# A change to a kernel

A Trainium2 kernel in Tile. Each change is traced through the code before it is run; then its result is given, and at the end why.

## The inputs

From the reference program:

~~~python
D_MODEL = 2048
BATCH = 1
SEQ = 256
DEPTH = 2
N_EVEN = (DEPTH + 1) // 2
N_ODD = DEPTH // 2
DN_ALPHA = (2.0 * DEPTH) ** 0.25
DN_BETA = (8.0 * DEPTH) ** -0.25
LN_EPS = 1e-5
CS_BLOCK = 128
POOL_WIDTH = D_MODEL // 2
POOL_WINDOWS = (2, 4, 8, 16)
POOL_GROUPS = len(POOL_WINDOWS)
POOL_GROUP_DIM = POOL_WIDTH // POOL_GROUPS
SB_HEADS = 8
SB_HEAD_DIM = (D_MODEL - POOL_WIDTH) // SB_HEADS
SB_WIDTH = SB_HEADS * SB_HEAD_DIM
SB_BLOCK = 128
EVEN_IN = POOL_WIDTH + 3 * SB_WIDTH
EVEN_MIX = POOL_WIDTH + SB_WIDTH
SGU_WIDTH = D_MODEL
SGU_GROUPS = 8
SGU_GROUP_DIM = SGU_WIDTH // SGU_GROUPS
SGU_CHUNK = 128
ODD_IN = 2 * SGU_WIDTH
FFN_DIM = 5632
N_EXPERTS = 8
TOP_K = 2
EXPERT_DIM = 1408
kernel_name = 'hybrid_pool_stickbreak_sgu_moe_deepnorm'
_first_inputs = setup_inputs
_narrow_inputs = setup_inputs
~~~

The reference program's inputs, by name, type and shape:

~~~text
x: float32 [1, 256, 2048]
even_w_in: float32 [1, 2048, 4096]
even_pool_w: float32 [1, 4, 256, 256]
even_pool_scale: float32 [1, 1024]
even_w_out: float32 [1, 2048, 2048]
even_ln1_g: float32 [1, 2048]
even_ln1_b: float32 [1, 2048]
even_ffn_w_gu: float32 [1, 2048, 11264]
even_ffn_w_down: float32 [1, 5632, 2048]
even_ln2_g: float32 [1, 2048]
even_ln2_b: float32 [1, 2048]
odd_w_in: float32 [1, 2048, 4096]
odd_sgu_ln_g: float32 [1, 2048]
odd_sgu_ln_b: float32 [1, 2048]
odd_sgu_w: float32 [1, 8, 128, 128]
odd_sgu_b: float32 [1, 8, 128]
odd_w_out: float32 [1, 2048, 2048]
odd_ln1_g: float32 [1, 2048]
odd_ln1_b: float32 [1, 2048]
odd_router: float32 [1, 2048, 8]
odd_moe_w_gu: float32 [1, 8, 2048, 2816]
odd_moe_w_down: float32 [1, 8, 1408, 2048]
odd_ln2_g: float32 [1, 2048]
odd_ln2_b: float32 [1, 2048]
~~~

## The kernel

This version passes the check below.

~~~python
import math
from contextlib import ExitStack
from functools import partial
import numpy as np
import concourse.bass as bass
import concourse.tile as tile
from concourse import mybir
F32 = mybir.dt.float32
F32R = mybir.dt.float32r
BF16 = mybir.dt.bfloat16
I32 = mybir.dt.int32
AF = mybir.ActivationFunctionType
ALU = mybir.AluOpType
AX = mybir.AxisListType
P = 128
D = 2048
KC = D // P
NT = 2
CB = 512
NCB = D // CB
WINDOWS = (2, 4, 8, 16)
NEXP = 8
FF_BLOCKS = 5632 // CB
EXP_W = (512, 512, 384)
EXP_KC = 1408 // P
ALPHA = 4.0 ** 0.25
EPS = 1e-5
PIECE = 4
HALF = 2
RSQRT_MAGIC = float(0x5F3759DF)
C_IDENT = 0
C_LT = 128
C_ONE = 256
C_IOTA1 = 384
C_IOTA8 = 512
C_MAIN = 520
C_NSUF = C_MAIN
C_NONE = C_NSUF + 128
C_NEG = C_NONE + 128
C_BAND = C_NEG + 128
C_ALL = C_BAND + 4 * 384
def make_consts():
    c = np.zeros((P, C_ALL), np.float32)
    i = np.arange(P)
    c[:, C_IDENT:C_IDENT + P] = np.eye(P)
    c[:, C_NSUF:C_NSUF + P] = np.where(i[:, None] >= i[None, :], -1.0, 0.0)
    c[:, C_NONE:C_NONE + P] = -1.0
    c[:, C_NEG:C_NEG + P] = np.where(i[:, None] >= i[None, :], -1e30, 0.0)
    c[:, C_LT:C_LT + P] = i[:, None] < i[None, :]
    c[:, C_ONE:C_ONE + P] = 1.0
    c[:, C_IOTA1:C_IOTA1 + P] = i[None, :] + 1
    c[:, C_IOTA8:C_IOTA8 + NEXP] = np.arange(NEXP)[None, :] - NEXP
    pos = np.arange(2 * P)
    for g, w in enumerate(WINDOWS):
        cnt = np.minimum(pos + 1, w).astype(np.float32)
        s, t = pos[:, None], pos[None, :]
        m = np.where((s <= t) & (s > t - w), np.float32(1.0) / cnt[None, :], np.float32(0.0))
        m = (m - np.eye(2 * P, dtype=np.float32)).astype(np.float32)
        o = C_BAND + g * 384
        c[:, o:o + 256] = m[:P]
        c[:, o + 256:o + 384] = m[P:, P:]
    return c
class Trunk:
    def __init__(self, ctx, tc, i, out):
        self.ctx, self.tc, self.nc, self.i, self.out = ctx, tc, tc.nc, i, out
    def pool(self, name, bufs=1, side=None, space=None):
        kw = {} if space is None else {"space": space}
        return self.tc.tile_pool(name=name, bufs=bufs, side=side, **kw)
    def acc(self):
        return self.pacc.tile([P, CB], F32, tag="acc", name="acc")
    def ps(self):
        return self.pps.tile([P, CB], F32, tag="ps", name="ps")
    def unit(self, name, dt=F32R, shape=None):
        return self.punit.tile(shape or [P, 8, P], dt, tag="unit", name=name)
    def after(self, ins, fence):
        if fence is not None:
            self.tc.add_manual_dep(ins.ins, fence.ins.name, mybir.DependencyInfo(
                mybir.DependencyClass.NoSync, mybir.DependencyReason.DATA), reason="order")
    def load(self, src, w=CB):
        nc = self.nc
        fence = self.plan.pop(0) if self.plan else None
        src = src.rearrange("p (k n) -> p k n", n=w)
        kc = src.shape[1]
        raw = self.praw.tile([P, kc, w], F32, tag="raw", name="raw")
        wh = self.pw.tile([P, kc, w], F32R, tag="wh", name="wh")
        wl = self.pw.tile([P, kc, w], F32R, tag="wl", name="wl")
        nc.sync.dma_start(raw, src)
        nc.scalar.copy(wh, raw)
        self.after(nc.vector.tensor_tensor(wl, raw, wh.bitcast(F32), ALU.subtract), fence)
        return wh, wl, kc
    def loads(self, src, w=CB):
        return [self.load(src[kg], w) for kg in range(src.shape[0])]
    def mm3(self, acc, xh, xl, wh, wl, first, last):
        mm = self.nc.tensor.matmul
        mm(acc, xh, wh, start=first, stop=False)
        mm(acc, xh, wl, start=False, stop=False)
        mm(acc, xl, wh, start=False, stop=last)
    def heads_first(self, groups, lhs, t):
        acc, mm = self.acc(), self.nc.tensor.matmul
        n = sum(g[2] for g in groups)
        k0, late = 0, []
        def remainders():
            for k, wl in late:
                mm(acc, lhs(k, t)[0], wl, start=False, stop=k == n - 1)
            late.clear()
        for wh, wl, kc in groups:
            now = []
            for j in range(kc):
                xh, xl = lhs(k0 + j, t)
                mm(acc, xh, wh[:, j, :], start=k0 + j == 0, stop=False)
                mm(acc, xl, wh[:, j, :], start=False, stop=False)
                now.append((k0 + j, wl[:, j, :]))
            remainders()
            late += now
            k0 += kc
        remainders()
        return acc
    def blocks(self, groups, lhs, tiles, w=CB, between=None, at=8):
        accs = {t: self.acc() for t in tiles}
        n = sum(g[2] for g in groups)
        k0 = 0
        for wh, wl, kc in groups:
            for s in range(0, kc, HALF):
                for t in tiles:
                    for j in range(s, min(s + HALF, kc)):
                        k = k0 + j
                        xh, xl = lhs(k, t)
                        self.mm3(accs[t][:, :w], xh, xl, wh[:, j, :], wl[:, j, :], k == 0, k == n - 1)
                self.step_fill()
                if between is not None and k0 + s + HALF >= at:
                    between()
                    between = None
            k0 += kc
        return accs
    def step_fill(self):
        if self.fill:
            stage = self.fill.pop(0)
            if stage is not None:
                stage()
    def block(self, groups, lhs, t, w=CB, between=None, at=8):
        return self.blocks(groups, lhs, [t], w, between, at)[t]
    def split_evac(self, src, hi, lo):
        self.nc.scalar.copy(hi, src)
        return self.nc.vector.tensor_tensor(lo, src, hi.bitcast(F32), ALU.subtract)
    def transpose4(self, src, n=4):
        ps = self.ps()
        for j in range(n):
            self.nc.tensor.transpose(ps[:, j * P:(j + 1) * P], src[:, j * P:(j + 1) * P], self.ident)
        return ps
    def load_gb(self, g, b):
        res = []
        for v in (g, b):
            cols = []
            for half in range(2):
                r = self.unit("gb", F32, [P, 1024])
                self.nc.sync.dma_start(r, v[half * 1024:(half + 1) * 1024].partition_broadcast(P))
                cols += [r[:, :CB], r[:, CB:]]
            res.append(cols)
        return res
    def stats_tile(self):
        return self.psm.tile([P, NCB, 6], F32, tag="stats", name="stats", bufs=4)
    def rstd(self, stats):
        nc, s = self.nc, self.psm
        mv = s.tile([P, 2], F32, tag="mv", name="mv", bufs=4)
        y = s.tile([P, 1], F32, tag="lny", name="lny", bufs=4)
        nc.vector.bn_aggr(mv, stats)
        v = s.tile([P, 1], F32, tag="lnv", name="lnv", bufs=4)
        w = s.tile([P, 1], F32, tag="lnw", name="lnw", bufs=4)
        q = s.tile([P, 1], F32, tag="lnq", name="lnq", bufs=4)
        nc.vector.tensor_scalar(v, mv[:, 1:2], EPS, None, ALU.add)
        nc.vector.tensor_scalar(y.bitcast(I32), v.bitcast(I32), -0.5, RSQRT_MAGIC, ALU.mult, ALU.add)
        nc.vector.tensor_scalar(w, v, -0.5, None, ALU.mult)
        for _ in range(3):
            nc.vector.scalar_tensor_tensor(q, y, w, y, ALU.mult, ALU.mult)
            self.last = nc.vector.scalar_tensor_tensor(y, q, 1.5, y, ALU.add, ALU.mult)
        return mv[:, 0:1], y
    def nmr(self, mean, rstd):
        r = self.psm.tile([P, 1], F32, tag="nmr", name="nmr", bufs=4)
        self.nc.vector.scalar_tensor_tensor(r, mean, -1.0, rstd, ALU.mult, ALU.mult)
        return r
    def ln_apply(self, x, mean, rstd, G, B, out=None):
        v = self.nc.vector
        out = x if out is None else out
        v.scalar_tensor_tensor(out, x, mean, G, ALU.subtract, ALU.mult)
        v.scalar_tensor_tensor(out, out, rstd, B, ALU.mult, ALU.add)
    def add_stats(self, t, n, acc, stats, first):
        nc = self.nc
        hs = self.h[t][:, n * CB:(n + 1) * CB]
        if first:
            nc.vector.scalar_tensor_tensor(hs, hs, ALPHA, acc, ALU.mult, ALU.add)
        else:
            nc.vector.tensor_tensor(hs, hs, acc, ALU.add)
        if stats is not None:
            nc.vector.bn_stats(stats[:, n, :], hs)
    def ln_to_lhs(self, t, stats, which, xT):
        nc = self.nc
        mean, rstd = self.rstd(stats)
        self.plan += [self.last] * (6 if t else 2)
        nmr = self.nmr(mean, rstd) if t else None
        gc, bc = self.lncols[:, 2 * which, :], self.lncols[:, 2 * which + 1, :]
        for half in range(2):
            xh = self.unit("xh")
            xl = self.unit("xl")
            for q in range(2):
                n = half * 2 + q
                hs = self.h[t][:, n * CB:(n + 1) * CB]
                if t:
                    nc.scalar.activation(hs, hs, AF.Identity, bias=nmr, scale=rstd)
                else:
                    nc.vector.tensor_scalar(hs, hs, mean, rstd, ALU.subtract, ALU.mult)
                ps = self.transpose4(hs).rearrange("p (c t) -> p c t", c=4)
                f = self.pln.tile([P, 4, P], F32, tag="lnT", name="lnT")
                for j in range(4):
                    c = n * 4 + j
                    nc.scalar.activation(f[:, j, :], ps[:, j, :], AF.Identity, bias=bc[:, c:c + 1],
                                         scale=gc[:, c:c + 1])
                self.split_evac(f, xh[:, q * 4:q * 4 + 4, :], xl[:, q * 4:q * 4 + 4, :])
            xT[t, half] = (xh, xl)
    def finish_h(self, G, B):
        v = self.nc.vector
        def piece(t, n, fence):
            hs = self.h[t][:, n * CB:(n + 1) * CB]
            self.after(v.tensor_tensor(hs, hs, G[n], ALU.mult), fence)
            v.tensor_tensor(hs, hs, B[n], ALU.add)
        self.todo = [(t, n, piece) for n in range(NCB) for t in range(NT)]
    def flush(self, fence, k=2):
        for _ in range(min(k, len(self.todo))):
            t, n, piece = self.todo.pop(0)
            piece(t, n, fence)
    @staticmethod
    def lhs_of(xT):
        def lhs(k, t):
            xh, xl = xT[t, k // 8]
            return xh[:, k % 8, :], xl[:, k % 8, :]
        return lhs
    def even_mixer(self):
        nc, i = self.nc, self.i
        xT = {}
        first = []
        def load_x(half, parts):
            raws = {}
            for t in range(NT):
                xT[t, half] = (self.unit("x0h"), self.unit("x0l"))
                raws[t] = self.unit("xraw", F32)
            for k in range(0, 8, 8 // parts):
                yield
                ks = slice(k, k + 8 // parts)
                for t in range(NT):
                    raw = raws[t][:, ks, :]
                    nc.sync.dma_start(raw, i["xT"][t, half].rearrange("p (k n) -> p k n", k=8)[:, ks, :])
                    hi, lo = xT[t, half]
                    self.split_evac(raw, hi[:, ks, :], lo[:, ks, :])
        w0 = i["even_w_in"][0]
        for half in range(2):
            xs = load_x(half, 4 if half == 0 else 2)
            next(xs)
            for k in range(8 * half, 8 * half + 8, 2):
                if half == 0 or k % 4 == 0:
                    next(xs, None)
                o = k % PIECE * CB
                if k == 0:
                    first += [self.load(w0[0, :, j * CB:(j + 1) * CB]) for j in range(2)]
                elif half == 0:
                    first.append(self.load(w0[k // PIECE, :, o:o + 2 * CB]))
                elif o == 0:
                    first.append(self.load(w0[k // PIECE]))
            next(xs, None)
        self.load_consts()
        lhs = self.lhs_of(xT)
        with self.pool("att", side="right") as pa:
            self.pa = pa
            self.ca = pa.tile([P, C_ALL - C_MAIN], F32, tag="ca", name="ca", bufs=1)
            self.band = self.ca[:, C_BAND - C_MAIN:]
            self.nsuf = self.ca[:, 0:P]
            self.none = self.ca[:, P:2 * P]
            self.poolw = pa.tile([P, 4, 2, 256], F32, tag="poolw", name="poolw", bufs=1)
            self.pscale = pa.tile([P, 8], F32, tag="pscale", name="pscale", bufs=1)
            self.negm = pa.tile([P, P], BF16, tag="negm", name="negm", bufs=1)
            self.identb = pa.tile([P, P], BF16, tag="identb", name="identb", bufs=1)
            self.mixA = None
            self.mixP = None
            v = {}
            qk = {}
            for n in range(8):
                groups = first if n == 0 else self.loads(i["even_w_in"][n])
                if n == 2:
                    nc.sync.dma_start(self.ca, i["consts"][:, C_MAIN:C_ALL])
                    nc.vector.tensor_copy(self.negm, self.ca[:, 2 * P:3 * P])
                    nc.vector.tensor_copy(self.identb, self.ident)
                    nc.sync.dma_start(self.poolw, i["even_pool_w"].rearrange("p (g c d) -> p g c d", g=4, c=2))
                    nc.sync.dma_start(self.pscale, i["even_pool_scale"])
                if n == 0:
                    for t in range(NT):
                        v[t] = self.unit("v", F32, [P, 1024])
                if 2 <= n < 6:
                    qk[n] = self.unit("qkT", F32, [P, 4, 2 * P])
                if n >= 6:
                    p = {}
                both = self.blocks(groups, lhs, range(NT)) if n == 0 else None
                for t in range(NT):
                    acc = both[t] if n == 0 else self.block(groups, lhs, t)
                    if n < 2:
                        nc.scalar.copy(v[t][:, n * CB:(n + 1) * CB], acc)
                    elif n < 6:
                        tok = pa.tile([P, CB], F32, tag="tok", name="tok", bufs=2)
                        nc.scalar.mul(tok, acc, 1.0 / math.sqrt(P) if n % 2 == 0 else 1.0)
                        ps = self.transpose4(tok).rearrange("p (c t) -> p c t", c=4)
                        nc.vector.tensor_copy(qk[n][:, :, t * P:(t + 1) * P], ps)
                    else:
                        p[t] = pa.tile([P, CB], F32, tag="p", name="p", bufs=3)
                        nc.scalar.copy(p[t], acc)
                        self.fill += self.pool_mixer(n - 6, t, p)
                if n in (3, 5):
                    self.fill += self.attention((n - 3) // 2, qk[n - 1], qk[n], v)
            while self.fill:
                self.step_fill()
        mixA, mixP = self.mixA, self.mixP
        def mlhs(k, t):
            m = mixA if k < 8 else mixP
            return m[t][0][:, k % 8, :], m[t][1][:, k % 8, :]
        return mlhs
    def attention(self, half, qT, kT, v):
        nc, pa = self.nc, self.pa
        if self.mixA is None:
            self.mixA = {t: (self.unit("mAh"), self.unit("mAl")) for t in range(NT)}
        W = 3 * P
        mm = nc.tensor.matmul
        Zs, As = {}, {}
        def scores(hl):
            Z = Zs[hl] = self.ps()
            mm(Z[:, 0:256], kT[:, hl, 0:P], qT[:, hl, :], start=True, stop=False, skip_group_check=True)
            mm(Z[:, 256:W], kT[:, hl, P:], qT[:, hl, P:], start=False, stop=False, skip_group_check=True)
            mm(Z[:, 0:P], self.identb, self.negm, start=False, stop=False, skip_group_check=True)
            mm(Z[:, 256:W], self.identb, self.negm, start=False, stop=False, skip_group_check=True)
            L = As[hl] = pa.tile([P, W], F32, tag="attL", name="attL", bufs=2)
            nc.scalar.activation(L, Z[:, :W], AF.Abs)
            nc.scalar.activation(L, L, AF.Exp, scale=-1.0)
            nc.scalar.activation(L, L, AF.Ln, bias=1.0)
            nc.vector.scalar_tensor_tensor(L, Z[:, :W], 0.0, L, ALU.max, ALU.add)
        def weights(hl):
            Z, L = Zs[hl], As[hl]
            mm(Z[:, :W], self.nsuf, L, start=False, stop=False, skip_group_check=True)
            mm(Z[:, P:256], self.none, L[:, 256:W], start=False, stop=True, skip_group_check=True)
            a = As[hl] = pa.tile([P, W], F32, tag="atta", name="atta", bufs=2)
            nc.scalar.activation(a, Z[:, :W], AF.Exp)
        def values(hl):
            a = As[hl]
            O = self.ps()
            head = half * 4 + hl
            hs = slice(head * P, (head + 1) * P)
            mm(O[:, 0:256], v[0][:, hs], a[:, 0:256], start=True, stop=False, skip_group_check=True)
            mm(O[:, P:256], v[1][:, hs], a[:, 256:W], start=False, stop=True, skip_group_check=True)
            for t in range(NT):
                hi, lo = self.mixA[t]
                self.split_evac(O[:, t * P:(t + 1) * P], hi[:, head, :], lo[:, head, :])
        S = [None if c == "-" else partial({"s": scores, "w": weights, "v": values}[c[0]], int(c[1])) for c in
             "s0 s1 - w0 w1 v0 s2 v1 s3 - w2 w3 v2 v3".split()]
        return S
    def pool_mixer(self, n, t, p):
        nc, pa = self.nc, self.pa
        mm = nc.tensor.matmul
        if self.mixP is None:
            self.mixP = {}
        dTs = {}
        def means(gl):
            bo = (n * 2 + gl) * 384
            ps = self.ps()
            for c in range(2):
                cs = slice(gl * 256 + c * P, gl * 256 + (c + 1) * P)
                o = ps[:, c * P:(c + 1) * P]
                if t == 0:
                    mm(o, p[0][:, cs], self.band[:, bo:bo + P], start=c == 0, stop=True, skip_group_check=True)
                else:
                    mm(o, p[0][:, cs], self.band[:, bo + P:bo + 256], start=c == 0, stop=False,
                       skip_group_check=True)
                    mm(o, p[1][:, cs], self.band[:, bo + 256:bo + 384], start=False, stop=True,
                       skip_group_check=True)
            dTs[gl] = pa.tile([P, 2, P], F32, tag="dT", name="dT", bufs=2)
            nc.scalar.copy(dTs[gl], ps[:, 0:256].rearrange("p (c t) -> p c t", c=2))
        def project(gl):
            if t not in self.mixP:
                self.mixP[t] = (self.unit("mPh"), self.unit("mPl"))
            hi, lo = self.mixP[t]
            g = n * 2 + gl
            y = self.ps()
            for d in range(2):
                for c in range(2):
                    mm(y[:, d * P:(d + 1) * P], self.poolw[:, g, c, d * P:(d + 1) * P], dTs[gl][:, c, :],
                       start=d == 0 and c == 0, stop=c == 1, skip_group_check=True)
            for d in range(2):
                ch = g * 2 + d
                sc = self.pscale[:, ch:ch + 1]
                ys = y[:, d * P:(d + 1) * P]
                nc.scalar.mul(hi[:, ch, :], ys, sc)
                nc.vector.scalar_tensor_tensor(lo[:, ch, :], ys, sc, hi[:, ch, :].bitcast(F32),
                                               ALU.mult, ALU.subtract)
        return [partial(means, 0), partial(means, 1), partial(project, 0), partial(project, 1)]
    def out_proj(self, w, lhs, g, b, router=None, norm=None):
        stats = [self.stats_tile() for _ in range(NT)]
        for n in range(NCB):
            groups = self.loads(w[n])
            if n == NCB - 1:
                G, B = self.load_gb(g, b)
            for t in range(NT):
                step = None
                if router is not None and n:
                    step = lambda: router(t, n - 1)
                elif norm is not None and t and n == NCB - 1:
                    step = lambda: norm(0, stats[0])
                acc = self.block(groups, lhs, t, between=step)
                self.add_stats(t, n, acc, stats[t], True)
                if router is not None and n == NCB - 1:
                    router(t, n)
        if norm is not None:
            norm(1, stats[1])
        return stats, G, B
    def ffn(self, xT, G, B, norm):
        nc, i = self.nc, self.i
        lhs = self.lhs_of(xT)
        stats = [self.stats_tile() for _ in range(NT)]
        with self.pool("ffn", side="right") as pf:
            def gate_up(j):
                accs = {}
                hT = {}
                for u in range(2):
                    groups = self.loads(i["even_ffn_gu"][j, u])
                    for t in range(NT):
                        accs[u, t] = (self.heads_first if j == u == t == 0 else self.block)(groups, lhs, t)
                        if j == 1 or (j == 0 and u == 1):
                            self.flush(self.lo_ins)
                        if u == 1:
                            hT[t] = self.swiglu(pf, accs[0, t], accs[1, t], CB, 4, "f")
                return hT
            def down(j, hT, last):
                groups = [self.loads(i["even_ffn_down"][j, n]) for n in range(NCB)]
                order = [(t, n) for t in range(NT) for n in range(NCB)] if last else \
                        [(t, n) for n in range(NCB) for t in range(NT)]
                G = B = None
                if last:
                    G, B = self.load_gb(i["even_ln2_g"], i["even_ln2_b"])
                for t, n in order:
                    acc = self.block(groups[n], lambda k, t: (hT[t][0][:, k, :], hT[t][1][:, k, :]), t)
                    self.add_stats(t, n, acc, stats[t] if last else None, j == 0)
                    if last and (t, n) in ((1, 0), (1, NCB - 1)):
                        norm(int(n == NCB - 1), stats[int(n == NCB - 1)])
                return G, B
            prev = None
            self.finish_h(G, B)
            self.lo_ins = None
            for j in range(FF_BLOCKS):
                hT = gate_up(j)
                if prev is not None:
                    down(j - 1, prev, False)
                prev = hT
            G, B = down(FF_BLOCKS - 1, prev, True)
        return G, B
    def swiglu(self, pf, gate, up, w, nch, tag):
        nc = self.nc
        s = self.pln.tile([P, CB], F32, tag="lnT", name="silu")
        nc.scalar.activation(s[:, :w], gate[:, :w], AF.Silu)
        nc.vector.tensor_tensor(s[:, :w], s[:, :w], up[:, :w], ALU.mult)
        ps = self.transpose4(s, nch)
        hi = pf.tile([P, 4, P], F32R, tag="hTh", name="hTh", bufs=4 if tag == "f" else 3)
        lo = pf.tile([P, 4, P], F32R, tag="hTl", name="hTl", bufs=4 if tag == "f" else 3)
        pv = ps[:, :w].rearrange("p (c t) -> p c t", c=nch)
        self.lo_ins = self.split_evac(pv, hi[:, :nch, :], lo[:, :nch, :])
        return hi, lo
    def sgu(self, xT, G0, B0):
        nc, i = self.nc, self.i
        lhs = self.lhs_of(xT)
        mix = {}
        with self.pool("sgu", side="right") as pg:
            wT = pg.tile([P, 8, P], F32, tag="sguw", name="sguw", bufs=1)
            bB = self.unit("sgub", F32)
            v = {(t, hf): pg.tile([P, 1024], F32, tag="sguv", name="sguv", bufs=4)
                 for t in range(NT) for hf in range(2)}
            mT = {}
            self.finish_h(G0, B0)
            stats = [self.stats_tile() for _ in range(NT)]
            G = B = None
            for n in range(8):
                groups = self.loads(i["odd_w_in"][n])
                if n == 1:
                    nc.sync.dma_start(wT, i["odd_sgu_w"].rearrange("p (g t) -> p g t", g=8))
                    nc.sync.dma_start(bB.rearrange("p g t -> p (g t)"), i["odd_sgu_b"].partition_broadcast(P))
                    nc.gpsimd.affine_select(wT, wT, pattern=[[0, 8], [1, P]], compare_op=ALU.is_ge, fill=0.0,
                                            base=0, channel_multiplier=-1)
                if n == 3:
                    G, B = self.load_gb(i["odd_sgu_ln_g"], i["odd_sgu_ln_b"])
                for t in range(NT):
                    acc = (self.heads_first if n == t == 0 else self.block)(groups, lhs, t)
                    if n < 4:
                        vs = v[t, n // 2][:, (n % 2) * CB:(n % 2 + 1) * CB]
                        nc.scalar.activation(vs, acc, AF.Gelu_apprx_tanh)
                        bs = nc.vector.bn_stats(stats[t][:, n, :], vs)
                        if n in (1, 2):
                            self.flush(bs)
                        if n == 3:
                            mean, rstd = self.rstd(stats[t])
                            for q in range(4):
                                vs = v[t, q // 2][:, (q % 2) * CB:(q % 2 + 1) * CB]
                                self.ln_apply(vs, mean, rstd, G[q], B[q])
                                ps = self.ps()
                                for j in range(4):
                                    c = q * 4 + j
                                    nc.tensor.matmul(ps[:, j * P:(j + 1) * P],
                                                     v[t, q // 2][:, (c % 8) * P:(c % 8 + 1) * P],
                                                     wT[:, c // 2, :], start=True, stop=True)
                                if q % 2 == 0:
                                    mT[t, q // 2] = self.unit("mT", F32)
                                nc.vector.tensor_tensor(
                                    mT[t, q // 2][:, (q % 2) * 4:(q % 2) * 4 + 4, :].rearrange(
                                        "p (g c) t -> p g c t", c=2),
                                    ps.rearrange("p (g c t) -> p g c t", g=2, c=2),
                                    bB[:, q * 2:q * 2 + 2, :].unsqueeze(2).to_broadcast([P, 2, 2, P]),
                                    ALU.add)
                    else:
                        q = n - 4
                        u = pg.tile([P, CB], F32, tag="sguu", name="sguu", bufs=1)
                        nc.scalar.activation(u, acc, AF.Gelu_apprx_tanh)
                        ps = self.transpose4(u).rearrange("p (c t) -> p c t", c=4)
                        m = self.pln.tile([P, 4, P], F32, tag="lnT", name="sgum")
                        cs = slice((q % 2) * 4, (q % 2) * 4 + 4)
                        nc.vector.tensor_tensor(m, ps, mT[t, q // 2][:, cs, :], ALU.mult)
                        if q % 2 == 0:
                            mix[t, q // 2] = (self.unit("mxh"), self.unit("mxl"))
                        hi, lo = mix[t, q // 2]
                        self.split_evac(m, hi[:, cs, :], lo[:, cs, :])
        return self.lhs_of(mix)
    def router_prep(self, pm):
        nc, i = self.nc, self.i
        self.gR = pm.tile([P, 2, P], F32, tag="Dt", name="gR", bufs=2)[:, 0, :].rearrange("p (k e) -> p k e", k=KC)
        tmp = self.pln.tile([P, KC * (NEXP + 2)], F32, tag="lnT", name="bR")
        bR = tmp[:, :KC * NEXP].rearrange("p (k e) -> p k e", k=KC)
        cols = tmp[:, KC * NEXP:].rearrange("p (a c) -> p a c", a=2)
        red = pm.tile([P, 2 * NEXP], F32, tag="rred", name="rred", bufs=1)
        self.rows = pm.tile([P, 2 * NEXP], F32, tag="rrows", name="rrows", bufs=1)
        nc.sync.dma_start(bR, i["odd_router"].rearrange("p (k e) -> p k e", k=KC))
        nc.sync.dma_start(cols, i["ln_cols"][:, 4 * KC:].rearrange("p (a c) -> p a c", a=2))
        for a, dst in ((0, self.gR), (1, bR)):
            nc.vector.tensor_tensor(dst, bR, cols[:, a, :].unsqueeze(2).to_broadcast([P, KC, NEXP]), ALU.mult)
            nc.vector.tensor_reduce(red[:, a * NEXP:(a + 1) * NEXP], dst.rearrange("p k e -> p e k"), AX.X, ALU.add)
        ps = self.ps()
        nc.tensor.matmul(ps[:, :2 * NEXP], self.c[:, C_ONE:C_ONE + P], red, start=True, stop=True)
        nc.vector.tensor_copy(self.rows, ps[:, :2 * NEXP])
        self.lg = [self.acc() for _ in range(NT)]
        nc.scalar.preload_act_table_set("natural_log_exp_and_others")
    def router_step(self, t, n):
        nc = self.nc
        ps = self.transpose4(self.h[t][:, n * CB:(n + 1) * CB])
        rT = self.pln.tile([P, CB], F32, tag="lnT", name="rT")
        nc.scalar.copy(rT, ps)
        for j in range(4):
            k = n * 4 + j
            nc.tensor.matmul(self.lg[t][:, :NEXP], rT[:, j * P:(j + 1) * P], self.gR[:, k, :],
                             start=k == 0, stop=k == KC - 1)
    def token_parts(self, src, dst, q, fence):
        cs = slice(q * CB, (q + 1) * CB)
        self.nc.scalar.copy(dst[0][:, cs], src)
        self.after(self.nc.vector.tensor_tensor(dst[1][:, cs], src, dst[0][:, cs].bitcast(F32), ALU.subtract), fence)
    def moe(self, pm, stats, G, B):
        nc, tc, i = self.nc, self.tc, self.i
        xtok = {}
        sel, pos1, gg = {}, {}, {}
        gall = pm.tile([P, 3, P], F32R, tag="gg", name="gg", bufs=1)
        nc.vector.tensor_copy(gall[:, 0, :], self.ident)
        nc.gpsimd.memset(gall[:, 1:, :].bitcast(F32), 0.0)
        mm = nc.tensor.matmul
        for t in range(NT):
            gg[t] = gall[:, 0:t + 2:t + 1, :]
        for t in range(NT):
            for half in range(2):
                xtok[t, half] = (self.unit("xth", shape=[P, 1024]), self.unit("xtl", shape=[P, 1024]))
        gates = {}
        for t in range(NT):
            mean, rstd = self.rstd(stats[t])
            if t == 0:
                self.plan += [self.last]
            nmr = self.nmr(mean, rstd)
            hs = [self.h[t][:, n * CB:(n + 1) * CB] for n in range(NCB)]
            if t:
                for n in range(NCB):
                    nc.scalar.activation(hs[n], hs[n], AF.Identity, bias=nmr, scale=rstd)
            lrow = pm.tile([P, NEXP], F32, tag="lrow", name="lrow", bufs=1)
            logits = pm.tile([P, NEXP], F32, tag="logits", name="logits", bufs=1)
            nc.vector.scalar_tensor_tensor(lrow, self.rows[:, :NEXP], nmr, self.rows[:, NEXP:],
                                           ALU.mult, ALU.add)
            nc.vector.scalar_tensor_tensor(logits, self.lg[t][:, :NEXP], rstd, lrow, ALU.mult, ALU.add)
            sel[t], gates[t] = self.top2(logits)
            if t == 0:
                for n in range(NCB):
                    self.ln_apply(hs[n], mean, rstd, G[n], B[n])
                h0 = hs
        fence = self.last
        self.plan += [fence] * 3
        self.keep_busy(8, self.c[:, :CB // 2].bitcast(BF16))
        self.after(nc.vector.tensor_tensor(hs[0], hs[0], G[0], ALU.mult), fence)
        self.after(nc.vector.tensor_tensor(hs[0], hs[0], B[0], ALU.add), fence)
        for t in range(NT):
            pp = self.ps()
            if t == 1:
                mm(pp[:, :NEXP], self.c[:, C_ONE:C_ONE + P], sel[0], start=True, stop=False)
            mm(pp[:, :NEXP], self.c[:, C_LT:C_LT + P], sel[t], start=t == 0, stop=True)
            pos1[t] = pm.tile([P, NEXP], F32, tag="pos1", name="pos1", bufs=2)
            ins = nc.vector.scalar_tensor_tensor(pos1[t], pp[:, :NEXP], 1.0, sel[t], ALU.add, ALU.mult)
            self.after(ins, fence)
        self.keep_busy(6, self.c[:, :CB // 2].bitcast(BF16))
        gat = self.gather(xtok, [pos1[t][:, 0:2] for t in range(NT)], gg, 0, 0)
        fence = self.last
        for n in range(NCB):
            if n:
                self.after(nc.vector.tensor_tensor(hs[n], hs[n], G[n], ALU.mult), fence)
                self.after(nc.vector.tensor_tensor(hs[n], hs[n], B[n], ALU.add), fence)
            self.token_parts(h0[n], xtok[0, n // 2], n % 2, fence)
            self.token_parts(hs[n], xtok[1, n // 2], n % 2, fence)
        for t in range(NT):
            gv = gg[t][:, 1, :2 * NEXP].rearrange("p (e s) -> p e s", s=2)
            nc.scalar.copy(gv[:, :, 0], gates[t])
            nc.vector.tensor_tensor(gv[:, :, 1], gates[t], gv[:, :, 0].bitcast(F32), ALU.subtract)
        cnt = self.ps()
        mm(cnt[:, :NEXP], self.c[:, C_ONE:C_ONE + P], sel[0], start=True, stop=False)
        mm(cnt[:, :NEXP], self.c[:, C_ONE:C_ONE + P], sel[1], start=False, stop=True)
        most = pm.tile([P, 1], I32, tag="most", name="most", bufs=1)
        nc.vector.tensor_reduce(most, cnt[:, :NEXP], AX.X, ALU.max)
        fstats = [self.stats_tile() for _ in range(NT)]
        for q in range(4):
            gat[3](q)
        gat[4]()
        for e in range(NEXP):
            cur = gat
            hT = self.expert_up(e, cur, e % 2)
            step = None
            if e % 2 and e + 1 < NEXP:
                gat = self.gather(xtok, [pos1[t][:, e + 1:e + 3] for t in range(NT)], gg, e + 1, 0)
                gat[4]()
                step = gat[3]
            self.expert_down(e, cur, e % 2, hT, e == 0, fstats if e == NEXP - 1 else None, step)
        G, B = self.load_gb(i["odd_ln2_g"], i["odd_ln2_b"])
        self.final_norm(fstats, G, B, self.ends)
        for t in range(NT):
            nc.scalar.copy(self.h[t][:, D - CB:], self.ends[t])
        most_v = nc.values_load(most[0:1, 0:1], min_val=0, max_val=2 * P)
        with tc.If(most_v > P):
            pr = pm.tile([P, NT, NEXP], F32, tag="pr", name="pr", bufs=1)
            for t in range(NT):
                nc.vector.tensor_copy(pr[:, t, :], pos1[t])
            with tc.For_i(0, NEXP) as e:
                gat = self.gather(xtok, [pr[:, t, 0:1] for t in range(NT)], gg, 0, P, num=1)
                gat[4]()
                for q in range(4):
                    gat[3](q)
                hT = self.expert_up(e, gat, 0)
                self.expert_down(e, gat, 0, hT, False, None)
                sh = self.pln.tile([P, NT, 3 * NEXP], F32, tag="lnT", name="sh")
                for t in range(NT):
                    gv = gg[t][:, 1, :2 * NEXP]
                    nc.vector.tensor_copy(sh[:, t, :NEXP], pr[:, t, :])
                    nc.vector.tensor_copy(sh[:, t, NEXP:], gv.bitcast(F32))
                    nc.vector.tensor_copy(pr[:, t, 0:NEXP - 1], sh[:, t, 1:NEXP])
                    nc.vector.tensor_copy(gv[:, 0:2 * NEXP - 2], sh[:, t, NEXP + 2:3 * NEXP])
            for t in range(NT):
                for n in range(NCB):
                    nc.vector.bn_stats(fstats[t][:, n, :], self.h[t][:, n * CB:(n + 1) * CB])
            self.final_norm(fstats, G, B)
    def final_norm(self, stats, G, B, ends=None):
        nc = self.nc
        mm, v = nc.tensor.matmul, nc.vector
        src = {(t, n): self.h[t][:, n * CB:(n + 1) * CB] for t in range(NT) for n in range(NCB)}
        if ends is not None:
            for t in range(NT):
                src[t, NCB - 1] = ends[t]
        own = [(0, 1), (0, 2), (1, 1)]
        rest = [(0, 3), (1, 2), (1, 3)]
        accs = {}
        for k in own:
            accs[k] = self.acc()
            mm(accs[k], self.ident, B[k[1]], start=True, stop=False)
        o2 = [self.pw.tile([P, NCB, CB], F32, tag="wh", name="o") for _ in range(NT)]
        o = {(t, n): o2[t][:, n, :] for t in range(NT) for n in range(NCB)}
        ms = [self.rstd(stats[t]) for t in range(NT)]
        nmr = [self.nmr(*m) for m in ms]
        def store(t, n):
            nc.sync.dma_start(self.out[t * P:(t + 1) * P, n * CB:(n + 1) * CB], o[t, n])
        for t in range(NT):
            self.ln_apply(src[t, 0], *ms[t], G[0], B[0], o[t, 0])
            store(t, 0)
        for t, n in own + rest:
            nc.scalar.activation(o[t, n], src[t, n], AF.Identity, bias=nmr[t], scale=ms[t][1])
            v.tensor_tensor(o[t, n], o[t, n], G[n], ALU.mult)
            if (t, n) in own:
                mm(accs[t, n], self.ident, o[t, n], start=False, stop=True)
        for t, n in rest:
            v.tensor_tensor(o[t, n], o[t, n], B[n], ALU.add)
        for k in range(3):
            nc.scalar.copy(o[own[k]], accs[own[k]])
            store(*own[k])
            store(*rest[k])
    def top2(self, logits):
        nc, s = self.nc, self.pm
        vec = nc.vector
        def small(tag, w=NEXP, bufs=2):
            return s.tile([P, w], F32, tag=tag, name=tag, bufs=bufs)
        m8 = small("m8", bufs=1)
        vec.max(m8, logits)
        i8 = self.c[:, C_IOTA8:C_IOTA8 + NEXP]
        eq, idx, ohs = [], [], []
        for r in range(2):
            eq.append(small(f"eq{r}", bufs=1))
            idx.append(small(f"idx{r}", 1, bufs=1))
            ohs.append(small(f"oh{r}", bufs=1))
            vec.scalar_tensor_tensor(eq[r], logits, m8[:, r:r + 1], i8, ALU.is_equal, ALU.mult)
            if r:
                vec.scalar_tensor_tensor(eq[r], ohs[0], 0.0, eq[r], ALU.is_equal, ALU.mult)
            vec.tensor_reduce(idx[r], eq[r], AX.X, ALU.min)
            if r:
                sel = small("sel")
                self.last = vec.scalar_tensor_tensor(sel, i8, idx[1], ohs[0], ALU.is_equal, ALU.add)
            vec.tensor_scalar(ohs[r], i8, idx[r], None, ALU.is_equal)
        ex = small("ex", 1, bufs=1)
        w1 = small("w1", 1, bufs=1)
        w2 = small("w2", 1, bufs=1)
        vec.tensor_tensor(ex, m8[:, 1:2], m8[:, 0:1], ALU.subtract)
        nc.scalar.activation(ex, ex, AF.Exp)
        vec.tensor_scalar(w1, ex, 1.0, None, ALU.add)
        vec.reciprocal(w1, w1)
        vec.tensor_tensor(w2, ex, w1, ALU.mult)
        gates = small("gates")
        vec.tensor_scalar(gates, ohs[0], w1, None, ALU.mult)
        vec.scalar_tensor_tensor(gates, ohs[1], w2, gates, ALU.mult, ALU.add)
        return sel, gates
    def gather(self, xtok, pos, gg, e, offset, num=2):
        nc, pm = self.nc, self.pm
        mm = nc.tensor.matmul
        Dt = []
        for t in range(NT):
            d = pm.tile([P, 2, P], F32R, tag="Dt", name="Dt", bufs=2)[:, :num, :]
            for p in range(num):
                if offset:
                    nc.vector.tensor_scalar(d[:, p, :], self.iota1, float(offset), pos[t][:, p:p + 1],
                                            ALU.add, ALU.is_equal)
                else:
                    self.last = nc.vector.tensor_scalar(d[:, p, :], self.iota1, pos[t][:, p:p + 1], None,
                                                        ALU.is_equal)
            Dt.append(d)
        xe = {}
        us = {}
        def quarter(q):
            for part in range(2):
                if q % (3 - num) == 0:
                    us[part] = self.unit("xe", shape=[P, (3 - num) * 4, num * P])
                u = us[part][:, q % (3 - num) * 4:q % (3 - num) * 4 + 4, :]
                for r in range(2):
                    ps = self.ps()
                    for j in range(2):
                        o = ps[:, j * num * P:(j + 1) * num * P]
                        c = q * 4 + r * 2 + j
                        cs = slice((c % 8) * P, (c % 8 + 1) * P)
                        for t in range(NT):
                            mm(o, xtok[t, c // 8][part][:, cs], Dt[t].rearrange("p a b -> p (a b)"),
                               start=j == 0 and t == 0, stop=t == 1, skip_group_check=True)
                    nc.scalar.copy(u[:, r * 2:r * 2 + 2, :],
                                   ps[:, :2 * num * P].rearrange("p (c t) -> p c t", c=2))
                xe[q, part] = u
        DTs, gss = [], []
        def slots():
            for p in range(num):
                ps = self.ps()
                for t in range(NT):
                    mm(ps[:, t * 256:(t + 1) * 256], Dt[t][:, p, :], gg[t], start=t == 0, stop=True,
                       skip_group_check=True)
                DT = pm.tile([P, NT, P], F32R, tag="DT", name="DT", bufs=3)
                pv = ps.rearrange("p (a b) -> p a b", a=2)
                nc.scalar.copy(DT, pv[:, :, 0:P])
                gs = pm.tile([P, 1], F32, tag="gs", name="gs", bufs=4)
                nc.vector.tensor_reduce(gs, pv[:, :, P + 2 * (e + p):P + 2 * (e + p) + 2], AX.XY, ALU.add)
                DTs.append(DT)
                gss.append(gs)
        return xe, DTs, gss, quarter, slots
    def expert_up(self, e, gat, p):
        i, pm = self.i, self.pm
        xe = gat[0]
        def lhs(k, t):
            ts = slice(p * P, (p + 1) * P)
            return xe[k // 4, 0][:, k % 4, ts], xe[k // 4, 1][:, k % 4, ts]
        hT = []
        for b, w in enumerate(EXP_W):
            accs = []
            for u in range(2):
                groups = self.loads(i["odd_moe_gu"][e, b * 2 + u] if b < 2 else i["odd_moe_gu2"][e, u], w)
                accs.append(self.block(groups, lhs, 0, w))
            hT.append(self.swiglu(pm, accs[0], accs[1], w, w // P, "m"))
        return hT
    def expert_down(self, e, gat, p, hT, first, stats, step=None):
        nc, i, pm = self.nc, self.i, self.pm
        DT, gs = gat[1][p], gat[2][p]
        def lhs(k, t):
            return hT[k // 4][0][:, k % 4, :], hT[k // 4][1][:, k % 4, :]
        for n in range(NCB):
            if step is not None:
                step(n)
            groups = []
            for k in range(0, EXP_KC, PIECE):
                o, kc = k * CB * P, min(PIECE, EXP_KC - k)
                src = i["odd_moe_down"][e, n][o:o + kc * CB * P].rearrange("(p m) -> p m", p=P)
                groups.append(self.load(src))
            acc = self.block(groups, lhs, 0)
            yh = pm.tile([P, CB], F32R, tag="yh", name="yh", bufs=1)
            yl = pm.tile([P, CB], F32R, tag="yl", name="yl", bufs=1)
            nc.scalar.mul(yh, acc, gs)
            nc.vector.scalar_tensor_tensor(yl, acc, gs, yh.bitcast(F32), ALU.mult, ALU.subtract)
            whole = stats is not None and n == NCB - 1
            pss = [self.ps() for _ in range(NT)]
            if whole:
                for t in range(NT):
                    nc.tensor.matmul(pss[t], self.ident, self.h[t][:, n * CB:], start=True, stop=False)
            for t in range(NT):
                ps = pss[t]
                nc.tensor.matmul(ps, DT[:, t, :], yh, start=not whole, stop=False)
                nc.tensor.matmul(ps, DT[:, t, :], yl, start=False, stop=True)
                if whole:
                    nc.vector.bn_stats(stats[t][:, n, :], ps)
                else:
                    self.add_stats(t, n, ps, None if stats is None else stats[t], first)
            if whole:
                self.ends = pss
    def load_consts(self):
        nc, i = self.nc, self.i
        nc.sync.dma_start(self.c, i["consts"][:, 0:C_MAIN])
        nc.sync.dma_start(self.lncols, i["ln_cols"][:, :4 * KC].rearrange("p (a c) -> p a c", a=4))
    def keep_busy(self, n, src):
        ps = self.ps()
        for _ in range(n):
            self.nc.tensor.matmul(ps, src[:, :P], src, start=True, stop=True)
    def build(self):
        nc, ctx, i = self.nc, self.ctx, self.i
        e = ctx.enter_context
        pc = e(self.pool("const"))
        self.psm = e(self.pool("small"))
        self.pln = e(self.pool("ln", 2))
        self.praw = e(self.pool("raw", 5))
        self.pw = e(self.pool("w", 4))
        self.punit = e(self.pool("units", 17))
        self.pacc = e(self.pool("acc", 4, space=bass.MemoryType.PSUM))
        self.pps = e(self.pool("ps", 4, space=bass.MemoryType.PSUM))
        self.c = pc.tile([P, C_MAIN], F32, tag="c", name="c")
        self.plan = []
        self.fill = []
        self.lncols = pc.tile([P, 4, KC], F32, tag="lncols", name="lncols")
        self.ident = self.c[:, C_IDENT:C_IDENT + P]
        self.iota1 = self.c[:, C_IOTA1:C_IOTA1 + P]
        nc.scalar.preload_act_table_set("natural_log_exp_and_others")
        zeros = self.unit("zeros", BF16, [P, CB])
        nc.vector.memset(zeros, 0.0)
        self.keep_busy(10, zeros)
        mlhs = self.even_mixer()
        ph = e(self.pool("h", side="right"))
        self.h = [ph.tile([P, D], F32, tag=f"h{t}", name=f"h{t}") for t in range(NT)]
        for t in range(NT):
            nc.sync.dma_start(self.h[t], i["x"][t * P:(t + 1) * P, :])
        xT, yT = {}, {}
        _, G, B = self.out_proj(i["even_w_out"], mlhs, i["even_ln1_g"], i["even_ln1_b"],
                                norm=lambda t, stats: self.ln_to_lhs(t, stats, 0, xT))
        G, B = self.ffn(xT, G, B, lambda t, stats: self.ln_to_lhs(t, stats, 1, yT))
        mlhs = self.sgu(yT, G, B)
        pm = e(self.pool("moe", side="right"))
        self.pm = pm
        self.router_prep(pm)
        stats, G, B = self.out_proj(i["odd_w_out"], mlhs, i["odd_ln1_g"], i["odd_ln1_b"], self.router_step)
        self.moe(pm, stats, G, B)
def trunk_kernel(tc, i, out):
    with ExitStack() as ctx:
        Trunk(ctx, tc, i, out).build()
def pack_cols(w, cols, width):
    n = w.shape[0] // (P * PIECE)
    v = np.stack([w[:, c:c + width] for c in cols])
    v = v.reshape(len(cols), n, PIECE, P, width)
    return np.ascontiguousarray(v.transpose(0, 1, 3, 2, 4)).reshape(len(cols), n, P, PIECE * width)
def layouts(x, even_w_in, even_pool_w, even_pool_scale, even_w_out, even_ln1_g, even_ln1_b,
            even_ffn_w_gu, even_ffn_w_down, even_ln2_g, even_ln2_b,
            odd_w_in, odd_sgu_ln_g, odd_sgu_ln_b, odd_sgu_w, odd_sgu_b, odd_w_out,
            odd_ln1_g, odd_ln1_b, odd_router, odd_moe_w_gu, odd_moe_w_down,
            odd_ln2_g, odd_ln2_b):
    a = {}
    x2 = np.ascontiguousarray(x[0])
    a["x"] = x2
    a["xT"] = np.ascontiguousarray(
        x2.reshape(NT, P, 2, 8, P).transpose(0, 2, 4, 3, 1)).reshape(NT, 2, P, 8 * P)
    a["consts"] = make_consts()
    cols = [3072, 3584, 1024, 2048, 1536, 2560, 0, 512]
    a["even_w_in"] = pack_cols(even_w_in[0], cols, CB)
    a["even_pool_w"] = np.ascontiguousarray(
        even_pool_w[0].reshape(4, 2, P, 256).transpose(2, 0, 1, 3)).reshape(P, 4 * 2 * 256)
    a["even_pool_scale"] = np.ascontiguousarray(even_pool_scale[0].reshape(8, P).T)
    wo = pack_cols(even_w_out[0], range(0, D, CB), CB)
    a["even_w_out"] = np.ascontiguousarray(np.roll(wo, wo.shape[1] // 2, axis=1))
    for n, v in (("even_ln1_g", even_ln1_g), ("even_ln1_b", even_ln1_b), ("even_ln2_g", even_ln2_g),
                 ("even_ln2_b", even_ln2_b), ("odd_ln1_g", odd_ln1_g), ("odd_ln1_b", odd_ln1_b),
                 ("odd_ln2_g", odd_ln2_g), ("odd_ln2_b", odd_ln2_b),
                 ("odd_sgu_ln_g", odd_sgu_ln_g), ("odd_sgu_ln_b", odd_sgu_ln_b)):
        a[n] = np.ascontiguousarray(v[0])
    ff = FF_BLOCKS * CB
    cols = [c for j in range(FF_BLOCKS) for c in (j * CB, ff + j * CB)]
    a["even_ffn_gu"] = pack_cols(even_ffn_w_gu[0], cols, CB).reshape(FF_BLOCKS, 2, KC // PIECE, P, PIECE * CB)
    wd = even_ffn_w_down[0].reshape(FF_BLOCKS, 4 // PIECE, PIECE, P, NCB, CB)
    a["even_ffn_down"] = np.ascontiguousarray(wd.transpose(0, 4, 1, 3, 2, 5)).reshape(
        FF_BLOCKS, NCB, 4 // PIECE, P, PIECE * CB)
    a["odd_w_in"] = pack_cols(odd_w_in[0], [2048, 2560, 3072, 3584, 0, 512, 1024, 1536], CB)
    a["ln_cols"] = np.ascontiguousarray(np.stack(
        [v[0].reshape(KC, P).T for v in (even_ln1_g, even_ln1_b, even_ln2_g, even_ln2_b, odd_ln1_g, odd_ln1_b)],
        axis=1)).reshape(P, 6 * KC)
    a["odd_sgu_w"] = np.ascontiguousarray(odd_sgu_w[0].transpose(2, 0, 1)).reshape(P, 8 * P)
    a["odd_sgu_b"] = np.ascontiguousarray(odd_sgu_b[0].reshape(8 * P))
    a["odd_w_out"] = pack_cols(odd_w_out[0], range(0, D, CB), CB)
    a["odd_router"] = np.ascontiguousarray(
        odd_router[0].reshape(KC, P, NEXP).transpose(1, 0, 2)).reshape(P, KC * NEXP)
    ed = EXP_KC * P
    gu = odd_moe_w_gu[0]
    a["odd_moe_gu"] = np.stack([pack_cols(gu[x], [0, ed, CB, ed + CB], CB) for x in range(NEXP)])
    a["odd_moe_gu2"] = np.stack([pack_cols(gu[x], [2 * CB, ed + 2 * CB], EXP_W[2]) for x in range(NEXP)])
    wd = odd_moe_w_down[0].reshape(NEXP, EXP_KC, P, NCB, CB)
    a["odd_moe_down"] = np.concatenate(
        [np.ascontiguousarray(wd[:, k:k + kc].transpose(0, 3, 2, 1, 4)).reshape(NEXP, NCB, P * kc * CB)
         for k, kc in ((k, min(PIECE, EXP_KC - k)) for k in range(0, EXP_KC, PIECE))], axis=2)
    return a
def build_nc(shapes):
    import concourse.bacc as bacc
    nc = bacc.Bacc("TRN2", target_bir_lowering=False, num_devices=1, dynamic_dma_scratch_size=1024)
    i = {n: nc.dram_tensor(f"in_{n}_dram", s, F32, kind="ExternalInput").ap() for n, s in shapes.items()}
    out = nc.dram_tensor("out_0_dram", (NT * P, D), F32, kind="ExternalOutput").ap()
    with tile.TileContext(nc) as tc:
        trunk_kernel(tc, i, out)
    return nc
def kernel(**inputs):
    from concourse.bass_utils import run_bass_kernel_spmd as run
    a = layouts(**{n: np.asarray(v) for n, v in inputs.items()})
    nc = build_nc({n: v.shape for n, v in a.items()})
    r = run(nc, [{f"in_{n}_dram": v for n, v in a.items()}], core_ids=[0])
    return r.results[0]["out_0_dram"].reshape(1, NT * P, D)
~~~

## The check

Each version is built for the chip and then run in the instruction-level simulator with its race detector on. The run must end, and the outputs must be finite and agree with the reference within bounds. A version can fail by a data race, a semaphore race, a deadlock, NaN or inf, wrong values, a read of memory that it has not written, or a refusal by the build. The simulator fills memory that was never written with NaN and refuses most reads of bytes that still belong to an earlier tile. Tile gives a tile its slot at its first write; tiles of one tag take their slots in the order in which the code first writes them, while other ready work may be reordered; a deadlock over slots is found when the kernel is built.

## Change 1, to the kernel above

~~~diff
--- before.py
+++ after.py
@@ -637,10 +637,10 @@
             self.expert_down(e, cur, e % 2, hT, e == 0, fstats if e == NEXP - 1 else None, step)
         G, B = self.load_gb(i["odd_ln2_g"], i["odd_ln2_b"])
         self.final_norm(fstats, G, B, self.ends)
-        for t in range(NT):
-            nc.scalar.copy(self.h[t][:, D - CB:], self.ends[t])
         most_v = nc.values_load(most[0:1, 0:1], min_val=0, max_val=2 * P)
         with tc.If(most_v > P):
+            for t in range(NT):
+                nc.scalar.copy(self.h[t][:, D - CB:], self.ends[t])
             pr = pm.tile([P, NT, NEXP], F32, tag="pr", name="pr", bufs=1)
             for t in range(NT):
                 nc.vector.tensor_copy(pr[:, t, :], pos1[t])
@@ -808,21 +808,26 @@
             yl = pm.tile([P, CB], F32R, tag="yl", name="yl", bufs=1)
             nc.scalar.mul(yh, acc, gs)
             nc.vector.scalar_tensor_tensor(yl, acc, gs, yh.bitcast(F32), ALU.mult, ALU.subtract)
-            whole = stats is not None and n == NCB - 1
-            pss = [self.ps() for _ in range(NT)]
-            if whole:
-                for t in range(NT):
-                    nc.tensor.matmul(pss[t], self.ident, self.h[t][:, n * CB:], start=True, stop=False)
+            if stats is not None and n == NCB - 1:
+                self.ends = self.scatter_whole(DT, yh, yl, n, stats)
+                break
             for t in range(NT):
-                ps = pss[t]
-                nc.tensor.matmul(ps, DT[:, t, :], yh, start=not whole, stop=False)
+                ps = self.ps()
+                nc.tensor.matmul(ps, DT[:, t, :], yh, start=True, stop=False)
                 nc.tensor.matmul(ps, DT[:, t, :], yl, start=False, stop=True)
-                if whole:
-                    nc.vector.bn_stats(stats[t][:, n, :], ps)
-                else:
-                    self.add_stats(t, n, ps, None if stats is None else stats[t], first)
-            if whole:
-                self.ends = pss
+                self.add_stats(t, n, ps, None if stats is None else stats[t], first)
+    def scatter_whole(self, DT, yh, yl, n, stats):
+        mm, v = self.nc.tensor.matmul, self.nc.vector
+        hs = [self.h[t][:, n * CB:(n + 1) * CB] for t in range(NT)]
+        ps = [self.ps() for _ in range(NT)]
+        mm(ps[0], self.ident, hs[0], start=True, stop=False)
+        mm(ps[0], DT[:, 0, :], yh, start=False, stop=False)
+        mm(ps[1], DT[:, 1, :], yh, start=True, stop=False)
+        mm(ps[1], self.ident, hs[1], start=False, stop=False)
+        for t in range(NT):
+            mm(ps[t], DT[:, t, :], yl, start=False, stop=True)
+            v.bn_stats(stats[t][:, n, :], ps[t])
+        return ps
     def load_consts(self):
         nc, i = self.nc, self.i
         nc.sync.dma_start(self.c, i["consts"][:, 0:C_MAIN])
~~~

### Trace

1. The diff in order.
 - `moe`: the two `nc.scalar.copy(self.h[t][:, D - CB:], self.ends[t])` move from before `values_load` to the first lines of `tc.If(most_v > P)`. Touched: `h0`, `h1` columns 1536 to 2047, and two PSUM tiles of tag "ps".
 - `expert_down`: `whole` and `pss` go. For `stats is not None and n == NCB - 1` it calls `scatter_whole` and breaks; otherwise it takes one `self.ps()` per t and always starts with `start=True`.
 - `scatter_whole`: new method. Two "ps" tiles, six matmuls, two `bn_stats`. For t=1 the product with `yh` comes first and the identity product second.

2. Which trips take the new branch? `fstats` is given only at e = 7, so only (e=7, n=3) enters it. There `e + 1 < NEXP` is false and `step` is None, so the break skips no gather quarter. n=3 is the last of `range(NCB)` and the break comes after `groups`, `acc`, `yh` and `yl` are made, so nothing else is lost. In the If, `expert_down(..., False, None)` has stats None and runs n=0..3 normally. For e=0, n=0, `first` is True and `add_stats` scales h by ALPHA as before. For e=7, `first` is False, so h plus the expert term, without ALPHA, is the right sum.

3. Operands of `scatter_whole`. `hs[t]` is `h[t][:, 1536:2048]`, 128 x 512 fp32; `self.ident` is 128 x 128 fp32; `DT[:, t, :]`, `yh` and `yl` are F32R. Each matmul pairs equal dtypes. The output is 512 fp32 columns, 2048 bytes, exactly one bank. `self.nc`, `self.h`, `self.ident` and `self.ps` all exist when it is called.

4. Does the swapped order on `ps[1]` lose the partial sum?
 - The Trainium skill's PSUM page says a `first_mm` matmul clears the bits over the bank and the quadrants written and overwrites, and that later matmuls without it add where the bit is set.
 - `mm(ps[1], DT[:, 1, :], yh, start=True, stop=False)` writes 128 partitions and 512 columns, so every bit of the bank is set.
 - `mm(ps[1], self.ident, hs[1], start=False, stop=False)` adds h1, and `yl` with `start=False, stop=True` adds the remainder.
 - For `ps[0]` the order is identity, `yh`, `yl`. Both sums hold three terms, each once.
 The partial sum survives; only fp32 rounding order differs on t=1.

5. Can an fp32 identity product follow an F32R product in one accumulation? PSUM holds fp32 partial sums for both. `attention` already adds an fp32 product (`self.nsuf`, L) with `start=False` after the bf16 products (`self.identb`), so the builder takes a group that changes input dtype with fp32 coming later. For these matmuls the bits depend on which quadrants and columns were written, not on the input dtype. Nothing is refused here.

6. Do the two open groups disturb each other? `ps[0]` is open while `ps[1]` starts with `start=True`. They are separate tiles, each padded to a bank, and the clear covers only the output's own bank. In the final loop `bn_stats` on `ps[0]` can run beside `mm(ps[1], ..., yl)`: VectorE reads one bank and TensorE writes another. The read of each bank is behind its own `stop=True` matmul by Tile's tracked dependency.

7. Is h column block 3 ready for the identity products? Its last writer is `add_stats(t, 3, ...)` at e=6, VectorE in place on `h[t]`. Tile tracks that write against the matmul read through the same tensor, giving a cross-engine wait. No expert writes it afterward outside the If.

8. Slots of tag "ps", bufs 4.
 - Non-whole trips: previously two handles were made up front, now one per t. First writes still come t=0 then t=1, each released after its `add_stats`.
 - Whole trip: first writes are `ps[0]`, then `ps[1]` third in the method. Both stay live for `self.ends`.
 - After it and before the If, `load_gb` takes two "unit" tiles per vector and `final_norm` takes three "acc" tiles, four "stats"-family small tiles and two "wh" tiles. None is tag "ps".
 Hence no request waits on `ends` before the If.

9. Inside the If, do `ends` starve the body? The copies are now their last reads and come first, and touch nothing that a later ps tile provides. Should the release come only after the copies, two slots are still free. Should it be deferred to the end of the If, the body still lives with two: `quarter` uses one ps at a time, `slots` one, `swiglu`'s `transpose4` one, and the new `expert_down` one per t. Each is drained by ScalarE or VectorE work that needs no further ps tile. No cycle forms in either case.

10. Who reads h block 3 when the If is not taken? The outer `final_norm(fstats, G, B, self.ends)` replaces `src[t, NCB - 1]` by `ends[t]` for both t, and `src` 0 to 2 come from h, complete since e=7. Its ACT reads `(0,3)` and `(1,3)` come from PSUM, and it writes only `o`. Nothing after the If reads h, so the missing copy harms nothing.

11. When it is taken, is the copied data right? `ends[t]` is never altered by `final_norm`; outputs go to `o[t, n]`. The copy puts the full sum into h before the `For_i`, in which `add_stats(t, 3, ps, None, False)` adds overflow terms. The recomputed `bn_stats(fstats...)` and the second `final_norm` with `ends=None` then read h. The copy is ScalarE and the first reader is VectorE inside the loop; Tile records write-then-read on `h[t]` across the loop entry, and ordinary reads of `pos1`, `gall` and `xtok` cross the same If boundary.

12. Is ends readable from a conditional block? The producing matmuls are outside it, before it in order, on TensorE; the reader is ScalarE, which may read PSUM. The earlier ACT readers of the same tiles sit before the block. VectorE's `bn_stats` of the same bank against ScalarE's reads: `rstd(stats[t])` depends on `bn_stats`, and the activations use its result, so the ACT reads follow the VectorE read of that bank. The moved copy comes later still on ScalarE.

13. Waits lost with the moved block: the copies ordered nothing else. `values_load` reads `most`, written by the `tensor_reduce` over `cnt`, and does not use h. DRAM rewrites of `out` in the If are as before and tracked by Tile.

14. Weighing. The riskiest new access is the ScalarE read of `self.ends` inside the If, with slots carried over the block; it closes because no tag "ps" tile is first written between `scatter_whole` and the copies, and the body needs at most one at a time. The swapped group on `ps[1]` closes by its full-bank `start=True`. No fault was found, so the forecast is that the version passes.

Verdict before the run: it passes the check (chance of passing: 88 in 100).

### Result

The version deadlocked.

~~~text
DeadlockException: Deadlock detected!
Tile ps_15304 (needed by I-15288, BassTileLoopBlock from kernel.py::647) is waiting for a slot of tag 'ps' (without tag= or offset=, a tile's tag is its name) of pool 'ps' (bufs=4); only 2 of that tag's slots are held (by ps_15175, ps_15176), but this control-flow block can't start until as many are free as its body uses.
If the tiles on a line above must be live at the same time, raise bufs= for their tag or give some of them another tag.
  line 941, in kernel: nc = build_nc({n: v.shape for n, v in a.items()})
  line 935, in build_nc: with tile.TileContext(nc) as tc:
~~~

## Trying a fix

Line 647, counted from the diff header, is `with tc.For_i(0, NEXP) as e:`. The loop block waits for tag "ps": of `bufs=4`, the two tiles `ps_15175` and `ps_15176` hold slots, likely the pair from `scatter_whole` kept in `self.ends`. Two free slots do not meet the body's requirement, although its tiles could be drained one after another. The moved copies at lines 642 and 643 are the pair's last readers. Placed inside the If, they likely defer the release of these outside tiles past the whole If, which contains the waiting loop: a cycle. Step 9 wrongly let the body live with two. Here the last read is therefore put before the If. With "ps" and "acc" each holding four banks, all eight are taken, so raising `bufs` or adding a tag has no room.

~~~diff
--- before.py
+++ after.py
@@ -638,8 +638,8 @@
         G, B = self.load_gb(i["odd_ln2_g"], i["odd_ln2_b"])
         self.final_norm(fstats, G, B, self.ends)
+        for t in range(NT):
+            nc.scalar.copy(self.h[t][:, D - CB:], self.ends[t])
         most_v = nc.values_load(most[0:1, 0:1], min_val=0, max_val=2 * P)
         with tc.If(most_v > P):
-            for t in range(NT):
-                nc.scalar.copy(self.h[t][:, D - CB:], self.ends[t])
             pr = pm.tile([P, NT, NEXP], F32, tag="pr", name="pr", bufs=1)
             for t in range(NT):
~~~

Both `ends` tiles are now last read before the If, so all four "ps" slots can be free when the loop starts, as in the passing kernel. `scatter_whole`, its swapped order for t=1 and the one-at-a-time tiles of the other trips stay. The remaining risk is a fault in that new method hidden by the build error: its two groups each start once in their own bank and sum three terms, so a pass is likely. Chance of passing: 94 in 100.

The patched version passed the check.

The run confirms that the build no longer stops once both copies precede the If, and that `scatter_whole` passes with it; the patched version was not run on a chip. It does not show when Tile releases a tile last read inside an If. The patch cures the fault for the check but gives up part of the change: the copies again run when the If is not taken.

## Why change 1 failed

The message gives the rule: a control-flow block "can't start until as many are free as its body uses". The `For_i` body writes 28 "ps" tiles: 1 in `slots`, 16 in `quarter`, 3 in `swiglu` and 8 in `expert_down`. The message has two of the tag's four slots held and the loop still waiting, so the body claims more than the two free ones; the exact number is not printed. Before the change the copies stood before `values_load`, so neither tile had a reader inside the If.

On a chip. The build stops while the instructions are being ordered, so no program exists and nothing reaches a chip.

The trace in hindsight. The forecast was wrong. Step 9 raised the right question and closed it wrongly. It said that with a release deferred to the end of the If "the body still lives with two", because each "ps" tile drains before the next is needed. That treats slots as taken one by one inside the loop. It was never checked whether a `For_i` block may claim its body's slots as a unit before it starts. The printed code showed where to look: `self.pool("ps", 4, ...)`, two tiles carried from outside the If, and a loop that takes its own tiles of that tag.

Step 14 rested on the same claim, with "at most one at a time". Step 8 correctly found no "ps" tile between `scatter_whole` and the copies, but that does not cover the loop after them. Its "four "stats"-family small tiles" is also a miscount: two calls each of `rstd` and `nmr` make twelve small tiles. The regrouped matmuls of `scatter_whole` stay unchanged in the patched version.

To carry over. When a tile from outside may still hold its slot as a control-flow block starts, as here where its last read moved into the If around a loop, count the held slots of its tag against what the block's whole body claims, not against its peak need at one moment.
